# A change to a kernel

A Trainium2 kernel in raw Bass. Each change is traced through the code before it is run; then its result is given, and at the end why.

## The inputs

From the reference program:

~~~python
D_MODEL = 1024
BATCH = 1
SEQ = 256
DEPTH = 2
CHUNK = 64
Q_BLOCK = 128
HEAD_DIM = 64
FOX_HEADS = 12
FOX_WIDTH = FOX_HEADS * HEAD_DIM
DIFF_HEADS = 6
DIFF_QK_WIDTH = DIFF_HEADS * 2 * HEAD_DIM
DIFF_V_DIM = 2 * HEAD_DIM
DIFF_V_WIDTH = DIFF_HEADS * DIFF_V_DIM
MEM_HEADS = 4
MEM_WIDTH = MEM_HEADS * HEAD_DIM
MEM_TOKENS = 256
MIX_WIDTH = FOX_WIDTH + MEM_WIDTH
ROPE_THETA = 500000.0
ROT_DIM = HEAD_DIM // 4
D_FF = 256 * ((8 * D_MODEL // 3 + 255) // 256)
N_EXPERTS = 8
TOP_K = 2
EXPERT_FF = 7 * D_MODEL // 2
N_A = DEPTH // 2
N_B = DEPTH - N_A
N_DENSE = (DEPTH + 1) // 2
N_MOE = DEPTH // 2
EPS = 1e-5
MAX_START = 4096
kernel_name = "yoco_fox_diffattn_mem_moe_trunk"
_drawn_inputs = setup_inputs
def setup_inputs(seed: int = 0) -> dict:
    key = jax.random.key(seed)
    ks = jax.random.split(key, 26)
    f32 = jnp.float32
    def w(k, shape, fan_in):
        return jax.random.normal(k, shape, f32) * (fan_in ** -0.5)
    def gain(k, shape):
        return 1.0 + 0.02 * jax.random.normal(k, shape, f32)
    start = jax.random.randint(ks[2], (BATCH, 1), 0, MAX_START, dtype=jnp.int32)
    positions = start + jnp.arange(SEQ, dtype=jnp.int32)[None, :]
    a_cols = 3 * FOX_WIDTH + FOX_HEADS + MEM_WIDTH
    return {
        "x": jax.random.normal(ks[0], (BATCH, SEQ, D_MODEL), f32),
        "mem": jax.random.normal(ks[1], (BATCH, MEM_TOKENS, D_MODEL), f32),
        "positions": positions,
        "mix_norm_g": gain(ks[3], (DEPTH, D_MODEL)),
        "ffn_norm_g": gain(ks[4], (DEPTH, D_MODEL)),
        "mem_norm_g": gain(ks[5], (DEPTH, D_MODEL)),
        "w_mem_kv": w(ks[6], (DEPTH, D_MODEL, 2 * MEM_WIDTH), D_MODEL),
        "w_out": w(ks[7], (DEPTH, MIX_WIDTH, D_MODEL), MIX_WIDTH),
        "w_in_a": w(ks[8], (N_A, D_MODEL, a_cols), D_MODEL),
        "b_forget": 0.1 * jax.random.normal(ks[9], (N_A, FOX_HEADS), f32),
        "w_q_b": w(ks[10], (N_B, D_MODEL, DIFF_QK_WIDTH + MEM_WIDTH), D_MODEL),
        "lambda_q1": 0.1 * jax.random.normal(ks[11], (N_B, HEAD_DIM), f32),
        "lambda_k1": 0.1 * jax.random.normal(ks[12], (N_B, HEAD_DIM), f32),
        "lambda_q2": 0.1 * jax.random.normal(ks[13], (N_B, HEAD_DIM), f32),
        "lambda_k2": 0.1 * jax.random.normal(ks[14], (N_B, HEAD_DIM), f32),
        "subln_g": gain(ks[15], (N_B, DIFF_V_DIM)),
        "kv_norm_g": gain(ks[16], (D_MODEL,)),
        "w_kv_shared": w(ks[17], (D_MODEL, DIFF_QK_WIDTH + DIFF_V_WIDTH), D_MODEL),
        "w_gate_up_dense": w(ks[18], (N_DENSE, D_MODEL, 2 * D_FF), D_MODEL),
        "w_down_dense": w(ks[19], (N_DENSE, D_FF, D_MODEL), D_FF),
        "w_router": w(ks[20], (N_MOE, D_MODEL, N_EXPERTS), D_MODEL),
        "w_gate_up_moe": w(ks[21], (N_MOE, N_EXPERTS, D_MODEL, 2 * EXPERT_FF), D_MODEL),
        "w_down_moe": w(ks[22], (N_MOE, N_EXPERTS, EXPERT_FF, D_MODEL), EXPERT_FF),
        "final_norm_g": gain(ks[23], (D_MODEL,)),
    }
def setup_inputs(seed=0):
    import zlib
    import numpy as np
    out = dict(_drawn_inputs(seed))
    spreads = {}
    factors = {'mem_norm_g': 5.764,
     'subln_g': 18.918,
     'kv_norm_g': 2.936,
     'final_norm_g': 8.448,
     'ffn_norm_g': 3.191}
    for name, (base, spread) in spreads.items():
        noise = np.random.default_rng([zlib.crc32(name.encode()), seed]).standard_normal(out[name].shape)
        drawn = base * np.exp(spread * noise) if base else spread * noise
        out[name] = __import__('jax').numpy.asarray(drawn.astype(out[name].dtype))
    for name, factor in factors.items():
        out[name] = (out[name] * factor).astype(out[name].dtype)
    return out
~~~

## The kernel

This version passes the check below. Parts that the changes do not touch are left out, as marked.

~~~python
import math
from contextlib import ExitStack
import concourse.bass as bass
from concourse import mybir
import numpy as np
P = 128
F32, F32R, BF16 = mybir.dt.float32, mybir.dt.float32r, mybir.dt.bfloat16
I32, U32 = mybir.dt.int32, mybir.dt.uint32
ALU, ACT, AX = mybir.AluOpType, mybir.ActivationFunctionType, mybir.AxisListType
D, SEQ, MEM = 1024, 256, 256
KC = D // P
NT = SEQ // P
HD = 64
FOX_H, DIFF_H, MEM_H = 12, 6, 4
FOX_W, MEM_W = FOX_H * HD, MEM_H * HD
DV = 2 * HD
D_FF, N_EXP, E_FF = 2816, 8, 3584
ROT = 16
HALF = ROT // 2
THETA = 500000.0
EPS = 1e-5
SCALE = HD ** -0.5
NEG = -1.0e30
LAM_INIT = 0.8 - 0.6 * math.exp(-0.3)
UNIT = 2048
RAW, SPLIT = 6, 3
WIDE = 256
PROJ = ([("mk", 0), ("mv", 0), ("mk", 1), ("mv", 1)]
        + [("q", i) for i in range(3)] + [("k", i) for i in range(3)] + [("v", i) for i in range(3)] + [("qm", 0)]
        + [("out", i) for i in range(4)]
        + [("kd", i) for i in range(3)] + [("vd", i) for i in range(3)]
        + [("qd", i) for i in range(3)] + [("qm", 1)]
        + [("out", i) for i in range(4)])
P_MEM, P_A, P_OUT0, P_KV, P_QB, P_OUT1, P_END = 0, 4, 14, 18, 24, 28, 32
FFN_STEPS = D_FF // WIDE
FFN_UNITS = 3 * FFN_STEPS
U_FFN = P_KV
U_KV = U_FFN + FFN_UNITS
U_MOE = U_KV + (P_END - P_KV)
MOE_STEPS = E_FF // 512
MOE_UNITS = 6 * MOE_STEPS
TB = 14
FILL = list(np.cumsum([4, 4, 4, 8, 4, 4, 4, 5, 4]))
NORM_FILL = [0, 1, 2, 4, 5, 6, 8]
FILL_BUF = [0, 1, 0, 1, 0, 1, 0, 1, 0]
def unit_of(p):
    return p if p < P_KV else U_KV + p - P_KV
def fill_of(p):
    for f, end in ((0, 2), (1, 4), (2, P_OUT0), (3, P_KV), (5, P_QB), (6, P_OUT1), (7, P_END)):
        if p < end:
            return f
def ffn_pos(kind, j):
    if kind == "D":
        return 4 + 3 * j if j < FFN_STEPS - 1 else FFN_UNITS - 1
    base = 0 if j == 0 else 3 * j - 1
    return base + (kind == "U")
def moe_pos(kind, j, a):
    if kind == "D":
        return (8 + 6 * j if j < MOE_STEPS - 1 else MOE_UNITS - 2) + a
    base = 0 if j == 0 else 6 * j - 2
    return base + 2 * (kind == "U") + a
def attention_plan(layer):
    if layer == 0:
        scores = [("fox", h) for h in range(FOX_H)] + [("mem", h) for h in range(MEM_H)]
        outs, last = scores, list(range(16))
    else:
        scores = [("diff", h) for h in range(2 * DIFF_H)] + [("mem", h) for h in range(MEM_H)]
        outs = [("diff", h) for h in range(DIFF_H)] + [("mem", h) for h in range(MEM_H)]
        last = [2 * r + 1 for r in range(DIFF_H)] + [12 + h for h in range(MEM_H)]
    return scores, outs, last
S_BASE = [0, 16]
R_BASE = [0, 16]
def build(nc, x, mem, positions, mix_norm_g, ffn_norm_g, mem_norm_g, w_mem_kv, w_out, w_in_a, b_forget, w_q_b,
          lambda_q1, lambda_k1, lambda_q2, lambda_k2, subln_g, kv_norm_g, w_kv_shared, w_gate_up_dense,
          w_down_dense, w_router, w_gate_up_moe, w_down_moe, final_norm_g, out):
    with ExitStack() as ctx:
        def sb(name, shape, dt=F32):
            return ctx.enter_context(nc.sbuf_tensor(name, shape, dt))
        def sem(name):
            return ctx.enter_context(nc.semaphore(name))
# ... lines 81 to 83 left out
        X = sb("X", [P, NT, D])
        hn = sb("hn", [P, NT, D])
        gain = sb("gain", [P, D])
        op_hi = [sb(f"op_hi{i}", [P, KC, SEQ], F32R) for i in range(2)]
        op_lo = [sb(f"op_lo{i}", [P, KC, SEQ], F32R) for i in range(2)]
        tok = sb("tok", [P, NT, D])
        mkT = [sb(f"mkT{i}", [P, 2, MEM]) for i in range(2)]
        mv = [sb(f"mv{i}", [P, 2, MEM_W]) for i in range(2)]
        qT = sb("qT", [P, 6, SEQ])
        kT = sb("kT", [P, 6, SEQ])
        v = sb("v", [P, NT, FOX_W])
        qmT = sb("qmT", [P, 2, SEQ])
        prob = [sb(f"prob{i}", [P, 512]) for i in range(3)]
        probT = [sb(f"probT{i}", [P, 512]) for i in range(2)]
        h2T_hi = [sb(f"h2T_hi{i}", [P, 512], F32R) for i in range(2)]
        h2T_lo = [sb(f"h2T_lo{i}", [P, 512], F32R) for i in range(2)]
        gate_act, h2 = prob[0:2], probT[0:2]
        ye = qT[:, 0:4, :].rearrange("p a b -> p (a b)")
        slot_oh = kT[:, 0, :].rearrange("p (t s) -> p t s", t=NT)
        slot_ohT = kT[:, 1, :]
        xg_hi, xg_lo = op_hi[1], op_lo[1]
        ident = sb("ident", [P, P])
# ... lines 106 to 123 left out
        sinv = sb("sinv", [P, NT, HALF])
        rot = prob[2][:, 0:4 * 12 * HALF].rearrange("p (a h n) -> p a h n", a=4, h=12)
        stat = sb("stat", [P, 8, 4, NT])
        fg = sb("fg", [P, 3, NT, FOX_H])
        ncum = sb("ncum", [FOX_H, SEQ])
        negm = sb("negm", [P, 32, NT])
        rsum = sb("rsum", [P, 32, NT])
        rinv = sb("rinv", [P, 32, NT])
# ... lines 132 to 138 left out
        comb = sb("comb", [P, NT, N_EXP])
        member = sb("member", [P, NT, N_EXP + 1])
        member_bf = sb("member_bf", [P, NT, N_EXP], BF16)
        rank = sb("rank", [P, NT, N_EXP + 1])
        iota8 = sb("iota8", [P, N_EXP])
        slot_no = sb("slot_no", [P, SEQ])
        over = sb("over", [P, 2])
        over_i = sb("over_i", [P, 1], I32)
        bank = [ctx.enter_context(nc.psum_tensor(f"bank{i}", [P, 512], F32)) for i in range(8)]
        raw_in = [sem(f"raw_in{i}") for i in range(RAW)]
        hi_ready = sem("hi_ready")
        lo_ready = sem("lo_ready")
        unit_used = sem("unit_used")
        x_in, mem_in, small_in, gain_in = sem("x_in"), sem("mem_in"), sem("small_in"), sem("gain_in")
        consts = sem("consts")
        masks = sem("masks")
        small_hi_ready, small_lo_ready = sem("small_hi_ready"), sem("small_lo_ready")
        norm_ss = sem("norm_ss")
        norm_var = sem("norm_var")
# ... lines 158 to 170 left out
        rowmax = sem("rowmax")
        exp_done = sem("exp_done")
        prob_ready = sem("prob_ready")
        pT_ready = sem("pT_ready")
# ... lines 175 to 193 left out
        def rows(w):
            return w.rearrange("(k p) n -> p k n", p=P)
# ... lines 196 to 219 left out
        def wide(t3, slot):
            return t3[:, slot, :].rearrange("p (k n) -> p k n", k=KC)
        block = ctx.enter_context(nc.Block())
        @block.sync
        def _(sp):
            def load(c, turns, src, shape):
                if not (isinstance(turns, int) and c + RAW * turns < RAW):
                    sp.wait_ge(lo_ready, c + RAW * turns - RAW + 1)
                dst = raw[:, c % RAW, :].rearrange("p (k n) -> p k n", k=shape)
                sp.dma_start(dst, src).then_inc(raw_in[c % RAW], 16)
            sp.dma_start(tok[:], mem[0].rearrange("(t p) d -> p t d", p=P)).then_inc(mem_in, 16)
            for p in range(P_KV):
# ... lines 232 to 234 left out
            def ffn_load(kind, j, turns=0, moved=0):
                c = U_FFN + ffn_pos(kind, j)
                if kind == "D":
                    src = down_v[:, bass.ds(2 * (j + moved), 2), :]
                    return load(c, turns, src, 2)
                col = (D_FF if kind == "U" else 0) + WIDE * (j + moved)
                load(c, turns, gu_v[:, :, bass.ds(col, WIDE)], KC)
# ... lines 242 to 256 left out
                    def go(kind, j):
                        for a in range(2):
                            c = base + moe_pos(kind, j, a)
                            if kind == "D":
                                src = dn_e[:, 4 * j + 2 * a:4 * j + 2 * a + 2, :]
                            else:
                                col = (E_FF if kind == "U" else 0) + 512 * j
                                src = gu_e[:, 4 * a:4 * a + 4, col:col + 512]
                            load(c, (MOE_UNITS // RAW) * e, src, 2 if kind == "D" else 4)
# ... lines 266 to 280 left out
        def _(pool):
            gains = [mem_norm_g[0], mem_norm_g[1], mix_norm_g[0], ffn_norm_g[0], kv_norm_g, mix_norm_g[1],
                     ffn_norm_g[1], final_norm_g]
            def load_gain(n):
                if n:
                    pool.wait_ge(hn_ready, 2 * n)
                g = gains[n].rearrange("(a d) -> a d", a=1)
                pool.dma_start(gain[:], g.to_broadcast([P, D])).then_inc(gain_in, 16)
# ... lines 289 to 298 left out
            with nc.allow_non_contiguous_dma("small columns"):
                for dst, src in smalls:
                    pool.dma_start(dst, src).then_inc(small_in, 16)
            g = nc.gpsimd
            g.memset(ident[:], 0.0).then_inc(masks, 1)
# ... lines 304 to 319 left out
            g.iota(iota8[:], pattern=[[1, N_EXP]], base=0, channel_multiplier=0,
                   allow_small_or_imprecise_dtypes=True).then_inc(masks, 1)
            for i in range(HALF):
                f = float(np.float32(THETA) ** np.float32(-(np.float32(i) * np.float32(2.0) / np.float32(ROT))))
                g.memset(inv_f[:, i:i + 1], f).then_inc(masks, 1)
            g.iota(slot_no[:], pattern=[[1, SEQ]], base=0, channel_multiplier=0,
                   allow_small_or_imprecise_dtypes=True).then_inc(masks, 1)
            g.memset(member[:, :, N_EXP:N_EXP + 1], 0.0).then_inc(masks, 1)
            pool.wait_ge(masks, 14 + HALF)
# ... lines 329 to 332 left out
        def _(act):
            a = nc.scalar
            own = [0]
            def step(ins):
                own[0] += 1
                ins.then_inc(act_step, 1)
                act.wait_ge(act_step, own[0])
            def split_hi(c, turns=0):
                r = c // RAW + 1 + turns
                act.wait_ge(raw_in[c % RAW], 16 * r)
                if not (isinstance(turns, int) and c + RAW * turns < SPLIT):
                    act.wait_ge(unit_used, c + RAW * turns - SPLIT + 1)
                a.copy(whi[:, c % SPLIT, :], raw[:, c % RAW, :]).then_inc(hi_ready, 1)
            def norm_act(n, src, ready):
                if n:
                    act.wait_ge(tr_ready, 4 * n)
                for s, val in ready:
                    act.wait_ge(s, val)
                for t in range(NT):
                    a.activation(hn[:, t, :], src[:, t, :], ACT.Square,
                                 accum_out=stat[:, n, 0, t:t + 1]).then_inc(norm_ss, 1)
                act.wait_ge(norm_var, n + 1 + (n > 5))
                a.activation(stat[:, n, 2, :], stat[:, n, 1, :], ACT.Sqrt).then_inc(norm_std, 1)
            def norm_fill_hi(n):
                if n < 7:
                    buf = op_hi[FILL_BUF[NORM_FILL[n]]]
                    for g in range(4):
                        act.wait_ge(tr_ready, 4 * n + g + 1)
                        t, h = g // 2, g % 2
                        a.copy(buf[:, 4 * h:4 * h + 4, t * P:(t + 1) * P],
                               bank[g][:].rearrange("p (c n) -> p c n", c=4)).then_inc(fill_hi, 1)
            def split_until(n, state=[0]):
                while state[0] < n:
                    split_hi(unit_of(state[0]))
                    state[0] += 1
# ... lines 368 to 379 left out
            act.wait_ge(lam_ready, 1)
            a.activation(lam[:, 2:4], lam[:, 0:2], ACT.Exp).then_inc(lam_exp, 1)
            split_until(P_A + 8)
            act.wait_ge(ang_ready, 1)
# ... lines 384 to 386 left out
            act.wait_ge(fl_sum, 1)
            step(a.activation(fg[:, 1], fg[:, 1], ACT.Exp))
            a.activation(fg[:, 1], fg[:, 1], ACT.Ln, bias=1.0).then_inc(fl_ln, 1)
            def attention_act(layer):
                scores, outs, last = attention_plan(layer)
                sb0, rb0 = S_BASE[layer], R_BASE[layer]
                done = [0]
                def exps(upto):
                    while done[0] <= min(upto, len(scores) - 1):
                        s = done[0]
                        g = sb0 + s
                        act.wait_ge(rowmax, g + 1)
                        if s >= 3:
                            owner = min(r for r in range(len(outs)) if last[r] >= s - 3)
                            act.wait_ge(pT_ready, rb0 + owner + 1)
                        elif layer:
                            act.wait_ge(pT_ready, rb0)
                        w0 = P if scores[s][0] != "mem" else MEM
                        w1 = MEM
                        a.activation(prob[s % 3][:, 0:w0], bank[s % 3][:, 0:w0], ACT.Exp,
                                     bias=negm[:, g, 0:1], accum_out=rsum[:, g, 0:1])
                        a.activation(prob[s % 3][:, w0:w0 + w1], bank[s % 3][:, w0:w0 + w1], ACT.Exp,
                                     bias=negm[:, g, 1:2], accum_out=rsum[:, g, 1:2]).then_inc(exp_done, 1)
                        done[0] += 1
                def fill(r):
                    kind, h = outs[r]
                    if kind == "diff" or h % 2 == 0:
                        return
                    c = h // 2 + (6 if kind == "mem" else 0)
                    act.wait_ge(pv_ready, rb0 + r + 1)
                    a.copy(op_hi[1][:, c, :], bank[5 + (r // 2) % 2][:, 0:SEQ]).then_inc(fill_hi, 1)
                for r in range(len(outs)):
                    exps((last[r - 1] if r else -1) + 3)
                    w = 512 if outs[r][0] == "mem" else 384
                    act.wait_ge(pT_ready, rb0 + r + 1)
                    if rb0 + r >= 2:
                        act.wait_ge(pv_ready, rb0 + r - 1)
                    a.copy(probT[r % 2][:, 0:w], bank[3 + r % 2][:, 0:w]).then_inc(pT_out, 1)
                    if r:
                        fill(r - 1)
                fill(len(outs) - 1)
            act.wait_ge(unit_used, 4)
            attention_act(0)
            split_until(P_KV)
            split_hi(U_FFN)
            split_hi(U_FFN + 1)
            norm_act(3, X, [(proj_out, P_KV)])
            norm_fill_hi(3)
            def ffn_silu(j, turns=0):
                act.wait_ge(unit_used, U_FFN + ffn_pos("G", j) + 1 + RAW * turns)
                a.activation(gate_act[j % 2][:], bank[4 + 2 * (j % 2)][:], ACT.Silu).then_inc(silu_done, 1)
            def ffn_h2_hi(j, moved=0):
                act.wait_ge(mul_done, j + 1 + moved)
                a.copy(h2T_hi[j % 2][:], h2[j % 2][:]).then_inc(h2_hi, 1)
# ... lines 441 to 470 left out
            act.wait_ge(top_ready, 1)
            a.activation(gates[:, :, 1], gates[:, :, 0], ACT.Exp).then_inc(gate_exp, 1)
            def experts_act(ps):
                ub = U_MOE + ps * N_EXP * MOE_UNITS
                tb = 2 * (ps + 1) + TB * N_EXP * ps
                hb = FFN_STEPS + MOE_STEPS * N_EXP * ps
                def gathered_hi(tbase):
                    for i in range(2):
                        act.wait_ge(tb_ready, tbase + i + 1)
                        a.copy(xg_hi[:, 4 * i:4 * i + 4, 0:P],
                               bank[7 - i][:].rearrange("p (c n) -> p c n", c=4)).then_inc(xg_hi_ready, 1)
                gathered_hi(tb - 2)
                with act.Fori(0, N_EXP) as e:
                    turns = (MOE_UNITS // RAW) * e
                    def hi(kind, j, k):
                        split_hi(ub + moe_pos(kind, j, k), turns)
                    def evac_T(j):
                        idx = 1 + j if j < MOE_STEPS - 1 else 9
                        act.wait_ge(tb_ready, tb + TB * e + idx + 1)
                        b = 7 - j % 2
                        a.copy(h2T_hi[j % 2][:], bank[b][:]).then_inc(h2_hi, 1)
                    for j in range(MOE_STEPS):
# ... lines 493 to 503 left out
                        act.wait_ge(unit_used, ub + moe_pos("G", j, 1) + 1 + MOE_UNITS * e)
                        act.wait_ge(mul_done, hb + MOE_STEPS * e + max(j - 1, 0))
                        a.activation(gate_act[j % 2][:], bank[2 + 2 * (j % 2)][:], ACT.Silu).then_inc(silu_done, 1)
                        if j:
# ... lines 508 to 526 left out
        def _(dve):
            d = nc.vector
            own = [0]
            def step(ins):
                own[0] += 1
                ins.then_inc(dve_step, 1)
                dve.wait_ge(dve_step, own[0])
            def split_lo(c, turns=0):
                dve.wait_ge(hi_ready, c + RAW * turns + 1)
                d.tensor_tensor(wlo[:, c % SPLIT, :], raw[:, c % RAW, :], whi[:, c % SPLIT, :].bitcast(F32),
                                ALU.subtract).then_inc(lo_ready, 1)
            def split_until(n, state=[0]):
                while state[0] < n:
                    split_lo(unit_of(state[0]))
                    state[0] += 1
            def norm_dve(n, src, eps_count):
                dve.wait_ge(norm_ss, 2 * n + 2)
                d.tensor_scalar(stat[:, n, 1, :], stat[:, n, 0, :], 1.0 / D, EPS, ALU.mult,
                                ALU.add).then_inc(norm_var, 1)
                dve.wait_ge(norm_std, eps_count)
                step(d.reciprocal(stat[:, n, 3, :], stat[:, n, 2, :]))
                dve.wait_ge(gain_in, 16 * (n + 1))
                for t in range(NT):
                    d.scalar_tensor_tensor(out=hn[:, t, :], in0=src[:, t, :], scalar=stat[:, n, 3, t:t + 1],
                                           in1=gain[:], op0=ALU.mult, op1=ALU.mult).then_inc(hn_ready, 1)
            def norm_fill_lo(n):
                f = NORM_FILL[n]
                hi, lo = op_hi[FILL_BUF[f]], op_lo[FILL_BUF[f]]
                for g in range(4):
                    t, h = g // 2, g % 2
                    dve.wait_ge(fill_hi, int(FILL[f]) - 3 + g)
                    d.tensor_tensor(lo[:, 4 * h:4 * h + 4, t * P:(t + 1) * P],
                                    bank[g][:].rearrange("p (c n) -> p c n", c=4),
                                    hi[:, 4 * h:4 * h + 4, t * P:(t + 1) * P].bitcast(F32),
                                    ALU.subtract).then_inc(fill_lo, 1)
# ... lines 562 to 603 left out
            step(d.tensor_tensor(lam4[:, :, 0, :], lam4[:, :, 0, :], lam4[:, :, 1, :], ALU.mult))
            d.tensor_reduce(lam[:, 0:2], lam4[:, :, 0, :], AX.X, ALU.add).then_inc(lam_ready, 1)
            dve.wait_ge(consts, 1)
            step(d.tensor_copy(pos_f[:], pos_i[:]))
# ... lines 608 to 614 left out
            for w, shift in ((1, 0.0), (2, 0.25)):
# ... lines 616 to 624 left out
                if w == 2:
                    step(d.tensor_scalar(ang[:, w], ang[:, w], math.pi / 2, None, ALU.add))
                ins = d.tensor_scalar(ang[:, w], ang[:, w], 3.1415925, -3.1415925, ALU.min, ALU.max)
                if w == 2:
                    ins.then_inc(ang_ready, 1)
# ... lines 630 to 636 left out
            for p in range(P_A, P_OUT0):
                take(p)
                split_until(min(p + 4, P_OUT0 + 3))
            dve.wait_ge(fl_ready, 1)
            for t in range(NT):
                step(d.tensor_tensor(fg[:, 0, t, :], bank[3][:, FOX_H * t:FOX_H * (t + 1)], b_f[:], ALU.add))
            step(d.tensor_scalar(fg[:, 2], fg[:, 0], -1.0, None, ALU.mult))
            d.tensor_tensor(fg[:, 1], fg[:, 0], fg[:, 2], ALU.min).then_inc(fl_sum, 1)
            dve.wait_ge(fl_ln, 1)
            dve.wait_ge(fl_sum, 1)
            d.scalar_tensor_tensor(out=fg[:, 2], in0=fg[:, 0], scalar=0.0, in1=fg[:, 1], op0=ALU.min,
                                   op1=ALU.subtract).then_inc(logf_ready, 1)
            dve.wait_ge(cum_ready, 1)
            d.tensor_scalar(ncum[:], bank[3][0:FOX_H, 256:512], -1.0, None, ALU.mult).then_inc(ncum_ready, 1)
            def attention_dve(layer):
                scores, outs, last = attention_plan(layer)
                sb0, rb0 = S_BASE[layer], R_BASE[layer]
                done = [0]
                def maxima(upto):
                    while done[0] <= min(upto, len(scores) - 1):
                        s = done[0]
                        g = sb0 + s
                        dve.wait_ge(score_ready, g + 1)
                        w0 = P if scores[s][0] != "mem" else MEM
                        d.tensor_reduce(negm[:, g, 0:1], bank[s % 3][:, 0:w0], AX.X, ALU.max, negate=True)
                        d.tensor_reduce(negm[:, g, 1:2], bank[s % 3][:, w0:w0 + MEM], AX.X, ALU.max,
                                        negate=True).then_inc(rowmax, 1)
                        done[0] += 1
                def fill(r):
                    kind, h = outs[r]
                    if kind == "diff":
                        dve.wait_ge(pv_ready, rb0 + r + 1)
                        d.tensor_copy(tok[:, :, DV * h:DV * (h + 1)],
                                      bank[5 + r % 2][:, 0:256].rearrange("p (t n) -> p t n", t=NT)).then_inc(o_out, 1)
                        return
                    if h % 2 == 0:
                        return
                    c = h // 2 + (6 if kind == "mem" else 0)
                    base = int(FILL[2] if layer == 0 else FILL[6])
                    dve.wait_ge(fill_hi, base + (c + 1 if layer == 0 else c - 5))
                    d.tensor_tensor(op_lo[1][:, c, :], bank[5 + (r // 2) % 2][:, 0:SEQ],
                                    op_hi[1][:, c, :].bitcast(F32), ALU.subtract).then_inc(fill_lo, 1)
                for r in range(len(outs)):
                    maxima((last[r - 1] if r else -1) + 3)
                    kind, h = outs[r]
                    s = last[r]
                    g = sb0 + s
                    dve.wait_ge(exp_done, g + 1)
                    w0 = P if kind != "mem" else MEM
                    if kind == "diff":
                        step(d.reciprocal(rinv[:, g - 1:g + 1, :], rsum[:, g - 1:g + 1, :]))
                        step(d.tensor_scalar(rinv[:, g, :], rinv[:, g, :], neg_lam, None, ALU.mult))
                        p1, p2 = prob[(s - 1) % 3], prob[s % 3]
                        for t, (c, w) in enumerate(((0, P), (P, MEM))):
                            step(d.tensor_scalar(p1[:, c:c + w], p1[:, c:c + w], rinv[:, g - 1, t:t + 1], None,
                                                 ALU.mult))
                            ins = d.scalar_tensor_tensor(out=p1[:, c:c + w], in0=p2[:, c:c + w],
                                                         scalar=rinv[:, g, t:t + 1], in1=p1[:, c:c + w],
                                                         op0=ALU.mult, op1=ALU.add)
                        ins.then_inc(prob_ready, 1)
                    else:
                        step(d.reciprocal(rinv[:, g, :], rsum[:, g, :]))
                        pr = prob[s % 3]
                        d.tensor_scalar(pr[:, 0:w0], pr[:, 0:w0], rinv[:, g, 0:1], None, ALU.mult)
                        d.tensor_scalar(pr[:, w0:w0 + MEM], pr[:, w0:w0 + MEM], rinv[:, g, 1:2], None,
                                        ALU.mult).then_inc(prob_ready, 1)
                    if r:
                        fill(r - 1)
                fill(len(outs) - 1)
            attention_dve(0)
            split_until(P_KV)
            for p in range(P_OUT0, P_KV):
                take(p)
                if p in (P_OUT0 + 1, P_OUT0 + 2):
                    split_lo(U_FFN + p - P_OUT0 - 1)
            dve.wait_ge(proj_out, P_KV)
            norm_dve(3, X, 4)
            norm_fill_lo(3)
            def ffn_mul(j, turns=0, moved=0):
                dve.wait_ge(unit_used, U_FFN + ffn_pos("U", j) + 1 + RAW * turns)
                dve.wait_ge(silu_done, j + 1 + moved)
                if j:
                    dve.wait_ge(h2_lo, j + moved)
                d.tensor_tensor(h2[j % 2][:], gate_act[j % 2][:], bank[5 + 2 * (j % 2)][:],
                                ALU.mult).then_inc(mul_done, 1)
            def ffn_h2_lo(j, moved=0):
                dve.wait_ge(h2_hi, j + 1 + moved)
                d.tensor_tensor(h2T_lo[j % 2][:], h2[j % 2][:], h2T_hi[j % 2][:].bitcast(F32),
                                ALU.subtract).then_inc(h2_lo, 1)
# ... lines 726 to 768 left out
            def qk_take(first, dst):
                for b in range(3):
                    dve.wait_ge(qk_tr, first + b + 1)
                    d.tensor_copy(dst[:, 2 * b:2 * b + 2, :],
                                  bank[b][:].rearrange("p (c n) -> p c n", c=2)).then_inc(qk_out, 1)
# ... lines 774 to 845 left out
                def one_hot(e):
                    for t in range(NT):
                        ins = d.tensor_scalar(slot_oh[:, t, :], slot_no[:, P * ps:P * (ps + 1)],
                                              rank[:, t, bass.ds(e, 1)], member[:, t, bass.ds(e, 1)],
                                              ALU.is_equal, ALU.mult)
                    ins.then_inc(oh_ready, 1)
                def gathered_lo(count):
                    for i in range(2):
                        dve.wait_ge(xg_hi_ready, count + i + 1)
                        d.tensor_tensor(xg_lo[:, 4 * i:4 * i + 4, 0:P],
                                        bank[7 - i][:].rearrange("p (c n) -> p c n", c=4),
                                        xg_hi[:, 4 * i:4 * i + 4, 0:P].bitcast(F32),
                                        ALU.subtract).then_inc(xg_lo_ready, 1)
# ... lines 859 to 862 left out
                    def lo(kind, j, k):
                        split_lo(ub + moe_pos(kind, j, k), turns)
                    def evac_T(j):
                        dve.wait_ge(h2_hi, hb + MOE_STEPS * e + j + 1)
                        d.tensor_tensor(h2T_lo[j % 2][:], bank[7 - j % 2][:], h2T_hi[j % 2][:].bitcast(F32),
                                        ALU.subtract).then_inc(h2_lo, 1)
# ... lines 869 to 909 left out
        def _(pe):
            m = nc.tensor
            def product(dst, pairs, start=True, stop=True):
                n = len(pairs)
                for i, ((sh, sl), (mh, ml)) in enumerate(pairs):
                    m.matmul(dst, sh, mh, start=start and i == 0, stop=False)
                    m.matmul(dst, sh, ml, start=False, stop=False)
                    last = m.matmul(dst, sl, mh, start=False, stop=stop and i == n - 1)
                return last
            def norm_transposes(n):
                if n:
                    pe.wait_ge(fill_lo, int(FILL[NORM_FILL[n] - 1]))
                for g in range(4):
                    t, h = g // 2, g % 2
                    pe.wait_ge(hn_ready, 2 * n + t + 1)
                    for c in range(4):
                        k = 4 * h + c
                        last = m.transpose(bank[g][:, P * c:P * (c + 1)], hn[:, t, P * k:P * (k + 1)], ident[:])
                    last.then_inc(tr_ready, 1)
# ... lines 929 to 949 left out
            def small_product(dst, f, lo_col, hi_col):
                hi, lo = op_hi[FILL_BUF[f]], op_lo[FILL_BUF[f]]
                n = hi_col - lo_col
                for t in range(NT):
                    sl = slice(P * t, P * (t + 1))
                    last = product(dst[:, n * t:n * (t + 1)],
                                   [((hi[:, k, sl], lo[:, k, sl]),
                                     (small_hi[:, k, lo_col:hi_col], small_lo[:, k, lo_col:hi_col]))
                                    for k in range(KC)])
                return last
            def attention_pe(layer):
                scores, outs, last_s = attention_plan(layer)
                sb0, rb0 = S_BASE[layer], R_BASE[layer]
                done = [0]
                def score(s):
                    kind, h = scores[s]
                    g = sb0 + s
                    if s >= 3:
                        pe.wait_ge(exp_done, g - 2)
                    b = bank[s % 3]
                    po, c = HD * (h % 2), h // 2
                    for t in range(NT):
                        sl = slice(P * t, P * (t + 1))
                        if kind == "mem":
                            mm = m.matmul(b[:, MEM * t:MEM * (t + 1)], qmT[po:po + HD, c, sl],
                                          mkT[layer][po:po + HD, c, :], start=True, stop=True)
                            continue
                        w = P * (t + 1)
                        o0 = P * t
                        m.matmul(b[:, o0:o0 + w], qT[po:po + HD, c, sl], kT[po:po + HD, c, 0:w], start=True,
                                 stop=False)
                        if kind == "fox":
                            m.matmul(b[:, o0:o0 + w], ident[0:FOX_H, h:h + 1].to_broadcast([FOX_H, P]),
                                     ncum[:, 0:w], start=False, stop=False)
                        mask = causal if kind == "fox" else chunked
                        mm = m.matmul(b[:, o0 + w - P:o0 + w], ident_bf[:], mask[:], start=False, stop=True)
                    mm.then_inc(score_ready, 1)
                def scores_until(upto):
                    while done[0] <= min(upto, len(scores) - 1):
                        score(done[0])
                        done[0] += 1
                def transposes(r):
                    kind, h = outs[r]
                    g = rb0 + r
                    pe.wait_ge(prob_ready, g + 1)
                    if g >= 2:
                        pe.wait_ge(pT_out, g - 1)
                    src = prob[(last_s[r] - (kind == "diff")) % 3]
                    b = bank[3 + r % 2]
                    for i in range(4 if kind == "mem" else 3):
                        j = 2 * (i % 2) + i // 2 if kind == "mem" else i
                        tr = m.transpose(b[:, P * j:P * (j + 1)], src[:, P * i:P * (i + 1)], ident[:])
                    tr.then_inc(pT_ready, 1)
                def values(r):
                    kind, h = outs[r]
                    g = rb0 + r
                    pe.wait_ge(pT_out, g + 1)
                    pT = probT[r % 2]
                    if kind == "diff":
                        if r >= 2:
                            pe.wait_ge(o_out, r - 1)
                        b = bank[5 + r % 2]
                        cols = slice(DV * h, DV * (h + 1))
                        m.matmul(b[:, 0:P], pT[:, 0:P], v[:, 0, cols], start=True, stop=True)
                        m.matmul(b[:, P:2 * P], pT[:, P:2 * P], v[:, 0, cols], start=True, stop=False)
                        mm = m.matmul(b[:, P:2 * P], pT[:, 2 * P:3 * P], v[:, 1, cols], start=False, stop=True)
                    else:
                        pair = r // 2
                        if layer == 0 and pair >= 2:
                            pe.wait_ge(fill_lo, int(FILL[2]) + pair - 1)
                        if layer == 1:
                            pe.wait_ge(o_out, DIFF_H)
                        b = bank[5 + pair % 2]
                        po = HD * (h % 2)
                        cols = slice(HD * h, HD * (h + 1))
                        val = v if kind == "fox" else mv[layer]
                        m.matmul(b[po:po + HD, 0:SEQ], val[:, 0, cols], pT[:, 0:SEQ], start=True, stop=False)
                        if kind == "fox":
                            mm = m.matmul(b[po:po + HD, P:SEQ], val[:, 1, cols], pT[:, 2 * P:3 * P], start=False,
                                          stop=True)
                        else:
                            mm = m.matmul(b[po:po + HD, 0:SEQ], val[:, 1, cols], pT[:, SEQ:2 * SEQ], start=False,
                                          stop=True)
                    mm.then_inc(pv_ready, 1)
                scores_until(2)
                for r in range(len(outs)):
                    transposes(r)
                    if r:
                        values(r - 1)
                    scores_until(last_s[r] + 3)
                values(len(outs) - 1)
            pe.wait_ge(consts, 1)
            norm_transposes(0)
            project(0)
            project(1)
            norm_transposes(1)
            project(2)
            project(3)
            norm_transposes(2)
# ... lines 1049 to 1053 left out
            pe.wait_ge(logf_ready, 1)
            m.matmul(bank[3][0:FOX_H, 256:512], fg[:, 2, 0, :], upper[:], start=True, stop=False)
            m.matmul(bank[3][0:FOX_H, 384:512], fg[:, 2, 1, :], upper[:, 0:P], start=False,
                     stop=True).then_inc(cum_ready, 1)
            pe.wait_ge(ncum_ready, 1)
            pe.wait_ge(proj_out, P_OUT0)
# ... lines 1060 to 1066 left out
            def ffn_up(kind, j, it=0):
                c = U_FFN + ffn_pos(kind, j)
                pe.wait_ge(lo_ready, c + RAW * it + 1)
                wh, wl = wide(whi, c % SPLIT), wide(wlo, c % SPLIT)
                b = bank[4 + 2 * (j % 2) + (kind == "U")]
                for c2 in range(2):
                    sl = slice(P * c2, P * (c2 + 1))
                    last = product(b[:, WIDE * c2:WIDE * (c2 + 1)],
                                   [((wh[:, k, sl], wl[:, k, sl]), (hi[:, k, :], lo[:, k, :])) for k in range(KC)])
                last.then_inc(unit_used, 1)
            def ffn_down(j, it=0, moved=0, first=False, final=False):
                c = U_FFN + ffn_pos("D", j)
                pe.wait_ge(h2_lo, j + 1 + moved)
# ... lines 1080 to 1089 left out
                last.then_inc(unit_used, 1)
            def ffn_pair(it, first=False):
                for j in (1, 2):
                    if j == 2 or not first:
                        pe.wait_ge(mul_done, j - 1 + 2 * it)
                    ffn_up("G", j, it)
                    ffn_up("U", j, it)
                    ffn_down(j - 1, it, 2 * it, first=first and j == 1)
# ... lines 1098 to 1103 left out
            def tok_transposes(ready, val, sem_out):
                pe.wait_ge(ready, val)
                for b in range(3):
                    for c in range(2):
                        for t in range(NT):
                            k = 2 * b + c
                            last = m.transpose(bank[b][:, WIDE * c + P * t:WIDE * c + P * (t + 1)],
                                               tok[:, t, P * k:P * (k + 1)], ident[:])
                    last.then_inc(sem_out, 1)
# ... lines 1113 to 1136 left out
            m.matmul(b[:, 64:72], ones_bf[:], member_bf[:, 0, :], start=True, stop=False)
            m.matmul(b[:, 64:72], ones_bf[:], member_bf[:, 1, :], start=False, stop=True).then_inc(rank_ready, 1)
            pe.wait_ge(route_ready, 1)
            def experts_pe(ps):
# ... lines 1141 to 1146 left out
                def gather(waits):
                    for i in range(2):
                        for s, val in waits[i]:
                            pe.wait_ge(s, val)
                        for c in range(4):
                            k = 4 * i + c
                            for t in range(NT):
                                last = m.matmul(bank[7 - i][:, P * c:P * (c + 1)], hn[:, t, P * k:P * (k + 1)],
                                                slot_oh[:, t, :], start=t == 0, stop=t == NT - 1)
                        last.then_inc(tb_ready, 1)
                gather([[(oh_ready, ob + 1)], []])
                with pe.Fori(0, N_EXP) as e:
                    def up(kind, j, a):
                        c = ub + moe_pos(kind, j, a)
                        pe.wait_ge(lo_ready, c + MOE_UNITS * e + 1)
                        wh = whi[:, c % SPLIT, :].rearrange("p (k n) -> p k n", k=4)
                        wl = wlo[:, c % SPLIT, :].rearrange("p (k n) -> p k n", k=4)
                        product(bank[2 + 2 * (j % 2) + (kind == "U")][:],
                                [((xg_hi[:, 4 * a + k, 0:P], xg_lo[:, 4 * a + k, 0:P]), (wh[:, k, :], wl[:, k, :]))
                                 for k in range(4)], start=a == 0, stop=a == 1).then_inc(unit_used, 1)
# ... lines 1167 to 1180 left out
                    def h2_transposes(j):
                        pe.wait_ge(mul_done, hb + MOE_STEPS * e + j + 1)
                        if j == 1:
                            pe.wait_ge(ohT_out, eb + e + 1)
                        elif 2 <= j < MOE_STEPS - 1:
                            pe.wait_ge(h2_lo, hb + MOE_STEPS * e + j - 1)
                        elif j == MOE_STEPS - 1:
                            pe.wait_ge(xg_lo_ready, xb + 2 * e + 3)
                        for c in range(4):
                            last = m.transpose(bank[7 - j % 2][:, P * c:P * (c + 1)],
                                               h2[j % 2][:, P * c:P * (c + 1)], ident[:])
                        last.then_inc(tb_ready, 1)
                    pe.wait_ge(xg_lo_ready, xb + 2 * e + 2)
                    for j in range(MOE_STEPS):
                        pe.wait_ge(mul_done, hb + MOE_STEPS * e + max(j - 1, 0))
                        up("G", j, 0)
                        if j == 0:
# ... lines 1198 to 1218 left out
                    for i in range(4):
# ... lines 1220 to 1223 left out
                        m.matmul(bank[6 + i % 2][:], slot_ohT[:, P * t:P * (t + 1)], ye[:, 512 * h:512 * (h + 1)],
                                 start=True, stop=True).then_inc(tb_ready, 1)
            experts_pe(0)
            flag = pe.value_load(over_i[0:1, 0:1], min_val=0, max_val=1)
            with pe.If(flag == 1):
                experts_pe(1)
_INS = ["x", "mem", "positions", "mix_norm_g", "ffn_norm_g", "mem_norm_g", "w_mem_kv", "w_out", "w_in_a", "b_forget",
        "w_q_b", "lambda_q1", "lambda_k1", "lambda_q2", "lambda_k2", "subln_g", "kv_norm_g", "w_kv_shared",
        "w_gate_up_dense", "w_down_dense", "w_router", "w_gate_up_moe", "w_down_moe", "final_norm_g"]
def kernel(**inputs):
# ... lines 1234 to 1238 left out
    for name in _INS:
        a = np.ascontiguousarray(inputs[name])
        arrays[f"in_{name}_dram"] = a
        args.append(nc.dram_tensor(f"in_{name}_dram", a.shape, _mybir.dt.from_np(a.dtype), kind="ExternalInput").ap())
    args.append(nc.dram_tensor("out_0_dram", (1, SEQ, D), F32, kind="ExternalOutput").ap())
# ... lines 1244 to 1247 left out
~~~

## The check

Each version is built for the chip and then run in the instruction-level simulator with its race detector on. The run must end, and the outputs must be finite and agree with the reference within bounds. A version can fail by a data race, a semaphore race, a deadlock, NaN or inf, wrong values, a read of memory that it has not written, or a refusal by the build. The simulator fills memory that was never written with NaN and refuses most reads of bytes that still belong to an earlier tile.

## Change 1, to the kernel above

~~~diff
--- before.py
+++ after.py
@@ -415,8 +415,8 @@
                     c = h // 2 + (6 if kind == "mem" else 0)
                     act.wait_ge(pv_ready, rb0 + r + 1)
                     a.copy(op_hi[1][:, c, :], bank[5 + (r // 2) % 2][:, 0:SEQ]).then_inc(fill_hi, 1)
+                exps(2)
                 for r in range(len(outs)):
-                    exps((last[r - 1] if r else -1) + 3)
                     w = 512 if outs[r][0] == "mem" else 384
                     act.wait_ge(pT_ready, rb0 + r + 1)
                     if rb0 + r >= 2:
@@ -424,6 +424,7 @@
                     a.copy(probT[r % 2][:, 0:w], bank[3 + r % 2][:, 0:w]).then_inc(pT_out, 1)
                     if r:
                         fill(r - 1)
+                    exps(last[r] + 3)
                 fill(len(outs) - 1)
             act.wait_ge(unit_used, 4)
             attention_act(0)
@@ -676,8 +677,7 @@
                     dve.wait_ge(fill_hi, base + (c + 1 if layer == 0 else c - 5))
                     d.tensor_tensor(op_lo[1][:, c, :], bank[5 + (r // 2) % 2][:, 0:SEQ],
                                     op_hi[1][:, c, :].bitcast(F32), ALU.subtract).then_inc(fill_lo, 1)
-                for r in range(len(outs)):
-                    maxima((last[r - 1] if r else -1) + 3)
+                def normalise(r):
                     kind, h = outs[r]
                     s = last[r]
                     g = sb0 + s
@@ -700,8 +700,19 @@
                         d.tensor_scalar(pr[:, 0:w0], pr[:, 0:w0], rinv[:, g, 0:1], None, ALU.mult)
                         d.tensor_scalar(pr[:, w0:w0 + MEM], pr[:, w0:w0 + MEM], rinv[:, g, 1:2], None,
                                         ALU.mult).then_inc(prob_ready, 1)
+                maxima(2)
+                normalise(0)
+                for r in range(len(outs)):
+                    if r + 1 < len(outs) and last[r + 1] <= last[max(r - 1, 0)] + 3:
+                        normalise(r + 1)
+                        late = False
+                    else:
+                        late = r + 1 < len(outs)
                     if r:
                         fill(r - 1)
+                    maxima(last[r] + 3)
+                    if late:
+                        normalise(r + 1)
                 fill(len(outs) - 1)
             attention_dve(0)
             split_until(P_KV)
~~~

### Trace

1. The diff, hunk by hunk.
 - ACT, `attention_act`: `exps(2)` now stands before the loop, and the call at the top of each trip is removed.
 - ACT, second part: `exps(last[r] + 3)` now ends trip r, after the `probT` copy and `fill(r - 1)`. Touched: `prob`, banks 0 to 2, `rowmax`, `exp_done`, `pT_ready`.
 - DVE, `attention_dve`: the `maxima(...)` call at the top of the loop goes, and the body becomes `normalise(r)`. Touched: `rinv`, `rsum`, `prob`, `prob_ready`, `exp_done`.
 - DVE, new loop: `maxima(2)`, `normalise(0)`, then per trip an early `normalise(r + 1)` if `last[r + 1] <= last[max(r - 1, 0)] + 3`, then `fill(r - 1)`, `maxima(last[r] + 3)`, and otherwise a late `normalise(r + 1)`.
 - No buffer, bank, shape or semaphore is new. The PE stream is unchanged.

2. ACT, layer 0 (`last` = 0..15, `sb0` = `rb0` = 0). `exps(2)` issues s = 0, 1, 2 with `act.wait_ge(rowmax, g + 1)`, values 1 to 3.
 - Trip 0 waits `pT_ready` 1, copies `probT[0]`, then runs `exps(3)`. For s = 3 the owner is the least r with `last[r] >= 0`, which is 0, so it waits `pT_ready` 1, already met.
 - Trip 7 ends with s = 10: owner 7, `pT_ready` 8, met by the wait earlier in that trip.
 - Trip 12 issues s = 15. Trips 13 to 15 issue none, because of `min(upto, len(scores) - 1)`.
 Does the overwrite of `prob[s % 3]` keep its guard? Yes: the `pT_ready` wait for the owner stays inside `exps`, whichever place calls it.

3. DVE, layer 0. `maxima(2)` posts `rowmax` 1 to 3, and `normalise(0)` waits `exp_done` 1.
 - Trip 0: `last[1]` = 1 <= `last[0] + 3` = 3, so `normalise(1)` comes early and waits `exp_done` 2. That needs the maximum of s = 1, already issued. Then `maxima(3)` waits `score_ready` 4.
 - PE issues score 3 after `transposes(0)`, which waits `prob_ready` 1 from `normalise(0)`. It also waits `exp_done` 1. No cycle.
 - Trip 1: `last[2]` = 2 <= 3, so `normalise(2)` waits `exp_done` 3, covered by `maxima(2)`. `fill(0)` returns, as h is even. `maxima(4)` waits for score 4, which PE issues after `transposes(1)` and `values(0)`; the latter needs `pT_out` 1, which ACT posts in trip 0.
 - Trip 7: `last[8]` = 8 <= `last[6] + 3` = 9; `normalise(8)` needs the maximum of s = 8, issued at the end of trip 5. Closed.
 - Trip 14: `normalise(15)` needs s = 15, whose maximum came in trip 12. Trip 15 normalises nothing.

4. Fills in layer 0. In trip 2 DVE `fill(1)` waits `fill_hi` base + 1. ACT posts it in its own trip 2 after `pv_ready` 2. PE `values(1)` comes after `transposes(2)`, which needs `prob_ready` 3; `normalise(2)` was issued in DVE trip 1. For pair 2, `values(4)` waits `fill_lo` base + 1, posted by DVE `fill(1)` in trip 2, well before. Layer 0 has no cycle.

5. Does early normalising race on `prob` or `rinv`? `normalise(r + 1)` works on `prob[s % 3]` after `exp_done`, and `rinv[:, g, :]` has its own row per g. PE reads `prob` after `prob_ready`, and the next exponential into that slot waits for `pT_ready`. The `reciprocal` is still followed by `step`, so the scalar read after it is ordered. This matters because the Trainium skill's VectorE page warns that the DRAIN does not make a same-engine read-after-write safe. The chain closes the question.

6. Layer 1. `attention_plan(1)` gives `last` = [1, 3, 5, 7, 9, 11, 12, 13, 14, 15], with `sb0` = `rb0` = 16. The printed functions handle this layer by `S_BASE[1]`, `kind == "diff"` and `layer == 1`; the calls for it stand in left-out lines. DVE runs:
 - `maxima(2)`: s = 0, 1, 2, so `done[0]` = 3 and `rowmax` reaches 19.
 - `normalise(0)`: s = 1, g = 17, `dve.wait_ge(exp_done, 18)`. ACT's `exps(2)` reaches 19, so it is met.
 - Trip 0: `last[1]` = 3, and `last[max(-1, 0)] + 3` = `last[0] + 3` = 4. The test 3 <= 4 holds, so `normalise(1)` is issued before `maxima(4)`.

7. What does `normalise(1)` wait for? s = 3, g = 19, so `dve.wait_ge(exp_done, g + 1)` is a wait for 20. Only `exps` increments `exp_done`, once per score. The twentieth comes from s = 3, behind `act.wait_ge(rowmax, g + 1)` = 20. Only `maxima` increments `rowmax`; its twentieth increment is s = 3, in `maxima(last[0] + 3)` = `maxima(4)`, which DVE issues after `normalise(1)`.
 Could an earlier call have covered s = 3? The only earlier call is `maxima(2)`, which stops at s = 2. The `max(r - 1, 0)` index credits trip 0 with maxima through 4, whereas it has them only through 2.

8. Can another engine free this? PE passes `transposes(0)` with `prob_ready` 17 and issues scores 3 and 4 after `exp_done` 17 and 18. ACT copies `probT[0]`, then stops in `exps(4)` at `rowmax` 20. PE then stops in `transposes(1)` at `prob_ready` 18, which `normalise(1)` would post. DVE waits for ACT, ACT waits for DVE. The Trainium skill's PSUM page calls the VectorE and ScalarE queues strict FIFO, so the later `maxima(4)` cannot pass the blocked wait.

9. Later layer-1 trips, briefly: trip 1 would compare `last[2]` = 5 with 4 and take the late branch after `maxima(6)`; trip 6 would compare 13 with `last[5] + 3` = 14, covered. Only trip 0 has the wrong condition. In layer 0 the same trip was harmless, because s = 1 lies under `maxima(2)`.

10. Weighing: the buffers and layer 0 hold. The cycle of step 7 does not depend on timing: in the first trip of the differential attention DVE waits for `exp_done` 20, which needs its own later `rowmax` 20. The forecast is a deadlock there, with no earlier race found.

Verdict before the run: it deadlocks (chance of passing: 3 in 100).

### Result

The version deadlocked.

~~~text
DeadlockException: Deadlock detected!
simulate(): machine quiescent with 17 timeline(s) still parked — deadlock:
  core 0 I-1355: parked on SemWait { wait: SyncWait { sync_type: semaphore, id: 139, ant_name: Some("rowmax"), wait_mode: sem_ge_imm, wait_value: Some(20), wait_reg: None }, receive_overhead_ns: 4 }
  core 0 I-2738: parked on SemWait { wait: SyncWait { sync_type: semaphore, id: 140, ant_name: Some("exp_done"), wait_mode: sem_ge_imm, wait_value: Some(20), wait_reg: None }, receive_overhead_ns: 7 }
  core 0 I-6219: parked on SemWait { wait: SyncWait { sync_type: semaphore, id: 141, ant_name: Some("prob_ready"), wait_mode: sem_ge_imm, wait_value: Some(18), wait_reg: None }, receive_overhead_ns: 12 }
[cut]
~~~

## Trying a fix

Step 7 of the trace found it: I-1355 is ACT at `rowmax` 20, I-2738 is `normalise(1)` at `exp_done` 20, I-6219 is PE at `prob_ready` 18. The early test must credit trip 0 with `maxima(2)` alone.

~~~diff
--- before.py
+++ after.py
@@ -704,5 +704,5 @@
                 normalise(0)
                 for r in range(len(outs)):
-                    if r + 1 < len(outs) and last[r + 1] <= last[max(r - 1, 0)] + 3:
+                    if r + 1 < len(outs) and last[r + 1] <= (last[r - 1] + 3 if r else 2):
                         normalise(r + 1)
                         late = False
~~~

In layer 1, 3 <= 2 fails, so `maxima(4)` posts `rowmax` 20 and 21 before `normalise(1)` waits `exp_done` 20; scores 3 and 4 need only `exp_done` 17 and 18. Layer 0 stays early, as 1 <= 2. Trips 1 to 4 run late, and trips 5 to 8 find their maxima already issued. No count or buffer changes. The remaining risk is a fault in layer 1 that the deadlock hid; `o_out` and the mem fills show none. Chance of passing: 95 in 100.

The patched version passed the check.

The patched version passed the whole check; it was not run on a chip. The patch cures the fault: layer 0 keeps every early `normalise(r + 1)`, and layer 1 keeps it in trips 5 to 8. It gives up the early one in layer 1's trip 0. One correction: "scores 3 and 4 need only `exp_done` 17 and 18" leaves out `transposes(0)`, issued before them, and its wait for `prob_ready` 17. No other printed place needs mending.

## Why change 1 failed

The deciding rule comes from the code: nothing on the DVE queue may wait for an exponential whose row maximum that queue issues later. In the original kernel, `maxima((last[r - 1] if r else -1) + 3)` stood before each normalisation and protected it.

A chip would likely hang too (not run): the Trainium skill's page on debugging hangs lists an unsatisfiable set of semaphore waits as a cause.

The trace in hindsight. The forecast of the trace was right, by the real cause. Steps 7 and 8 decided it, and both hold. Step 6 took the layer-1 calls from left-out lines; the message settles that layer 1 runs, since its values fit the offset of 16. The trace named no second fault, and the pass of the patched version showed none behind the first.

To carry over. When a stage is moved ahead of the loop call that feeds it, check the first trip by itself: a clamped index such as `max(r - 1, 0)` can credit a call not yet issued. Run every plan the function serves, since layer 0 passes where layer 1 stops.
